# A change to a kernel

A Trainium2 kernel in raw Bass. Each change is traced through the code before it is run; then its result is given, and at the end why.

## The inputs

From the reference program:

~~~python
D_MODEL = 1024
BATCH = 1
SEQ = 512
DEPTH = 2
D_CONV = D_MODEL
CONV_WIDTH = 3
RET_HEADS = 4
RET_QK_DIM = 128
RET_V_DIM = 256
RET_QK = RET_HEADS * RET_QK_DIM
RET_V = RET_HEADS * RET_V_DIM
CHUNK = 128
ROPE_BASE = 10000.0
D_FF = 4 * D_MODEL
EPS = 1e-6
MAX_START = 1024
IN_SIZES = (D_CONV, D_CONV, D_CONV, RET_QK, RET_QK, RET_V, RET_V, D_MODEL, D_MODEL)
D_IN = 3 * D_CONV + 2 * RET_QK + 2 * RET_V + 2 * D_MODEL
DEPTH_2 = 1
GRID_W = 64
CTX_LEN = 256
N_MIXERS = 2
N_MOD = 6
NORM_EPS = 1e-6
NA_HEADS = 16
NA_HEAD_DIM = D_MODEL // NA_HEADS
NA_WIN_H = 8
NA_WIN_W = 16
HY_FILTER_WIDTH = 64
HY_EMB_DIM = 33
HY_BANDS = (HY_EMB_DIM - 1) // 2
HY_SHORT_WIDTH = 3
HY_DECAY_TARGET = 1e-2
HY_SHORT_DECAY_PCT = 0.3
HY_LONG_DECAY_PCT = 1.5
D_FF_2 = 2816
FFN_CONV_WIDTH = 3
_drawn_inputs = setup_inputs
def setup_inputs(seed=0):
    out = dict(first_inputs(seed))
    for name, value in second_inputs(seed + 1).items():
        if name != "x":
            out[name + "_2"] = value
    return out
def setup_inputs(seed=0):
    import zlib
    import numpy as np
    out = dict(_drawn_inputs(seed))
    spreads = {}
    factors = {'ret_norm': 6.576,
     'norm_final': 2.727,
     'l0_norm1_2': 7.842,
     'l0_na_q_gain_2': 8.0,
     'l0_na_k_gain_2': 8.0,
     'l0_na_rpb_2': 8.0,
     'l0_ffn_conv_b_2': 31.567,
     'l0_norm2_2': 8.0}
    for name, (base, spread) in spreads.items():
        noise = np.random.default_rng([zlib.crc32(name.encode()), seed]).standard_normal(out[name].shape)
        drawn = base * np.exp(spread * noise) if base else spread * noise
        out[name] = __import__('jax').numpy.asarray(drawn.astype(out[name].dtype))
    for name, factor in factors.items():
        out[name] = (out[name] * factor).astype(out[name].dtype)
    return out
~~~

## The kernel

This version passes the check below. Parts that the changes do not touch are left out, as marked.

~~~python
from contextlib import ExitStack
import numpy as np
import concourse.bass as bass
from concourse import mybir
F32 = mybir.dt.float32
F32R = mybir.dt.float32r
I32 = mybir.dt.int32
ACT = mybir.ActivationFunctionType
ALU = mybir.AluOpType
AX_X = mybir.AxisListType.X
P = 128
D = 1024
DT = D // P
S = 512
DEPTH = 2
EPS = 1e-6
RING = 4
BLK = DT * P
LOW_COLS = 2 * P
RH, RQK, RV = 4, 128, 256
TOK = S // P
ROPE_BASE = 10000.0
FF = 4 * D
FF_GROUPS = FF // D
V_WIDE = 512
V_TILES = D // V_WIDE
QK_JOBS = 2 * RH
V_JOBS = RH * RV // P
G_JOBS = RH * RV // P
PAIR_JOBS = 2 * DT
CONV_JOBS = 3 * DT
O_JOBS = DT
# ... lines 33 to 41 stand in the diff
LAYER_JOBS = JOB_FF + FF_GROUPS * FF_GROUP_JOBS
TILE_H = 0
TILE_V = TILE_H + DT
TILE_QK = TILE_V + V_JOBS
TILE_OG = TILE_QK + QK_JOBS
TILE_BZ = TILE_OG + DT
TILE_MIX = TILE_BZ + DT
TILE_H2 = TILE_MIX + DT
TILE_FF = TILE_H2 + DT
LAYER_TILES = TILE_FF + FF_GROUPS * DT
EV_G = 0
EV_RET = EV_G + G_JOBS
EV_MIX = EV_RET + DT
EV_LAYER = EV_MIX + DT
MOD_TILES = 6 * DT
MOD_LAYER = MOD_TILES // DEPTH
MOD_GROUP = MOD_LAYER // FF_GROUPS
MOD_CTX = 2 * DT * MOD_GROUP // MOD_TILES
MOD_REST = MOD_GROUP - MOD_CTX
# ... lines 61 to 63 left out
CTX = 256
# ... lines 65 to 104 left out
PAR_NORM1 = 0
PAR_NORM2 = PAR_NORM1 + DT
PAR_RET = PAR_NORM2 + DT
PAR_CONV = PAR_RET + DT
# ... lines 109 to 116 left out
PAR_BMOD = PAR_CB2 + FF2_T
PAR_BCTX = PAR_BMOD + 2 * MOD_TILES
PAR_FREQ = PAR_BCTX + 4 * DT
PAR_COND = PAR_FREQ + 1
PARAMS = -(-(PAR_COND + 2 * DT) // 8) * 8
HALF_PI = float(np.pi / 2)
PI_LOW = 3.1415925
INV_2PI = float(1.0 / (2.0 * np.pi))
TWO_PI_1 = 6.28125
TWO_PI_2 = 1.9350051879882812e-03
TWO_PI_3 = float(2 * np.pi - 6.28125 - 1.9350051879882812e-03)
ROUND_MAGIC = 12582912.0
def build(nc, x, ctx_in, weights, mod_weights, params, positions, decay, key_mask, rpb, block_ones, ident, out):
# ... lines 130 to 133 left out
    with ctx:
        sem = lambda name: ctx.enter_context(nc.semaphore(name))
        KB = 1024
        base = -(-nc.sbuf_base // 64) * 64
        def at(name, offset, shape, dt=F32):
            return nc.alloc_sbuf_tensor_at(name, [P, *shape], dt, offset=base + offset)
# ... lines 140 to 142 left out
        X = at("X", 0, [DT, S])
        H_hi, H_lo, Hf, Hlf = pair("H", 16 * KB)
        A_hi, A_lo, Af, Alf = pair("A", 48 * KB)
        B_hi, B_lo, Bf, Blf = pair("B", 80 * KB)
        C_hi, C_lo, Cf, Clf = pair("C", 112 * KB)
# ... lines 148 to 150 left out
        decay_sb = at("decay_sb", 192 * KB, [RH, S])
        rope = at("rope", 200 * KB, [2, S])
        par = at("par", 204 * KB, [PARAMS])
        ones = at("ones", 204 * KB + 4 * PARAMS, [P])
        mod = at("mod", 204 * KB + 4 * PARAMS + 512, [2 * MOD_TILES])
        cond = at("cond", 204 * KB + 4 * PARAMS + 512 + 8 * MOD_TILES, [DT, 2])
        eps = at("eps", 204 * KB + 4 * PARAMS + 512 + 8 * MOD_TILES + 64, [1])
        small = at("small", 204 * KB + 4 * PARAMS + 512 + 8 * MOD_TILES + 96, [8])
        mod_ctx = at("mod_ctx", 204 * KB + 4 * PARAMS + 512 + 8 * MOD_TILES + 320, [4 * DT])
# ... lines 160 to 165 stand in the diff
        SQUARES = (2, 0)
        ctx_acc = at("ctx_acc", 106 * KB, [MOD_CTX, P])
        mod_w = at("mod_w", 80 * KB, [MOD_GROUP, BLK])
        ST = at("ST", 112 * KB, [3, 2, S], F32R)
        st_tmp = at("st_tmp", 124 * KB, [2, S])
        V_hi = at("V_hi", 80 * KB, [TOK, RH * RV], F32R)
        V_lo = at("V_lo", 96 * KB, [TOK, RH * RV], F32R)
        z_pos = at("z_pos", 124 * KB, [S], I32)
# ... lines 174 to 202 left out
        gains = at("gains", 204 * KB + 4 * PARAMS + 512 + 8 * MOD_TILES + 128, [3 * DT + 8])
        stat = at("stat", 204 * KB + 4 * PARAMS + 512 + 8 * MOD_TILES + 256, [12])
        MIN, SUM, INV, IDLE = 0, 2, 4, 6
        CTX_BANK, SUM_BANK, SCORE_BANKS, TURN_BANK, OUT_BANK = 2, 3, (4, 5), 6, 7
# ... lines 207 to 213 stand in the diff
        jobs_done = sem("jobs_done")
        bank_free = sem("bank_free")
        tiles_ready = sem("tiles_ready")
        ev_ready = sem("ev_ready")
        ss_ready = sem("ss_ready")
        ms_ready = sem("ms_ready")
        rt_ready = sem("rt_ready")
# ... lines 221 to 224 left out
        pv_done = sem("pv_done")
        o_copied = sem("o_copied")
        var_ready = sem("var_ready")
        dev_ready = sem("dev_ready")
# ... lines 229 to 235 stand in the diff
        xn_squared = sem("xn_squared")
        par_loaded = sem("par_loaded")
        decay_loaded = sem("decay_loaded")
        angles_ready = sem("angles_ready")
# ... lines 240 to 275 left out
        def vector(which, m=0, who=0):
# ... lines 277 to 280 left out
        def all_of(which, who=0):
# ... lines 282 to 298 left out
        def _(sp):
# ... lines 300 to 329 left out
            for m in range(DT):
                sp.wait_ge(bank_free, ROUNDS * RING - DT + RING + m + 1)
# ... lines 332 to 374 left out
        def _(pe):
            def product(dst, w, xs, start, stop):
                for a, (l, r) in enumerate(((0, 0), (0, 1), (1, 0))):
                    mm = nc.tensor.matmul(dst, w[l], xs[r], start=start and a == 0, stop=stop and a == 2)
                return mm
            def job(n, q, hi, lo, tiles, kt=DT):
                pe.wait_ge(w_lo_ready, n + 1)
                pe.wait_ge(bank_free, n + 1)
                for k in range(kt):
                    if tiles is not None:
                        pe.wait_ge(tiles_ready, tiles + (k + 1))
# ... lines 386 to 396 stand in the diff
                if by_token:
                    for t in range(TOK):
                        nc.tensor.matmul(ps[:, TOKEN_BANK, 2 * t:2 * t + 2], E[:, SUMSQ, t * P:(t + 1) * P],
                                         ones[:, 0:2], start=True, stop=True)
                nc.tensor.matmul(ps[:, NORM_BANK, :], ones[:, :], E[:, SUMSQ, :], start=True,
                                 stop=True).then_inc(ms_ready, 1)
            def value_jobs(L, n0, tiles):
# ... lines 404 to 410 stand in the diff
                        pe.wait_ge(w_lo_ready, n0 + i * RING + (q + 1))
                        for kk in range(V_TILES):
                            k = q * V_TILES + kk
                            pe.wait_ge(tiles_ready, tiles + (k + 1))
                            for t in range(TOK):
                                mm = product(ps[:, i * TOK + t, :],
                                             (H_hi[:, k, t * P:(t + 1) * P], H_lo[:, k, t * P:(t + 1) * P]),
# ... lines 418 to 427 stand in the diff
                    product(ps[:, RET_BANKS[u % 3], 0:S - j * P], (A_hi[:, RH + h, k_tile], A_lo[:, RH + h, k_tile]),
                            (A_hi[:, h, j * P:S], A_lo[:, h, j * P:S]), True, True).then_inc(sc_ready, 1)
                def values(u):
                    h, j = divmod(u, TOK)
                    pe.wait_ge(st_ready, L * 16 + (u + 1))
                    if j == 0 and h >= 2:
                        pe.wait_ge(o_copied, L * RH + (h - 1))
                    n = S - j * P
                    for t in range(2):
                        v = slice((2 * h + t) * P, (2 * h + t + 1) * P)
                        mm = product(ps[:, O_BANKS[h % 2] + t, j * P:S], (V_hi[:, j, v], V_lo[:, j, v]),
                                     (ST[:, u % 3, 0, 0:n], ST[:, u % 3, 1, 0:n]), j == 0, j == TOK - 1)
                    mm.then_inc(pv_done, 1)
                def variance(h):
                    pe.wait_ge(o_copied, L * RH + (h + 1))
                    if h:
                        pe.wait_ge(dev_ready, L * RH + h)
                    nc.tensor.matmul(ps[:, VAR_BANK, :], ones[:, :], Alf[:, h, :], start=True, stop=False)
# ... lines 446 to 460 stand in the diff
            for L in range(DEPTH):
                n = L * LAYER_JOBS
# ... lines 463 to 477 stand in the diff
                            job(n + JOB_MIX + i * RING + q, q, H_hi, H_lo, tiles + TILE_H)
                        else:
                            job(n + JOB_MIX + i * RING + q, q, B_hi, B_lo, tiles + TILE_BZ)
                jobs(n + JOB_O, O_JOBS, A_hi, A_lo, tiles + TILE_MIX)
                for g in range(FF_GROUPS):
                    hi, lo = ((A_hi, A_lo), (C_hi, C_lo))[g % 2]
                    ng = n + JOB_FF + g * FF_GROUP_JOBS
                    if g == 0:
                        job(ng, 0, H_hi, H_lo, tiles + TILE_H2)
# ... lines 487 to 511 left out
            def dense(T, kind, first, last):
# ... lines 513 to 521 left out
                for k in range(first, last):
                    if T == 0 and kind == "k":
                        pe.wait_ge(tiles_ready, ATT_TILE + (k + 1))
# ... lines 525 to 543 left out
            def head_sums(T, kind):
                pe.wait_ge(sq_ready[kind], T + 1)
                if kind == "kc":
                    dst, src = ps[:, CTX_BANK, CTX:2 * CTX], sq_kc
                    pe.wait_ge(vt_ready, 2 * T)
                elif kind == "k":
                    dst, src = ps[:, SUM_BANK, :], sq_k
                    pe.wait_ge(v_ready, 2 * T)
                else:
                    dst, src = ps[:, SUM_BANK, :], sq_q
                    pe.wait_ge(root_ready["k"], T + 1)
                nc.tensor.matmul(dst, block_sb[:, :], src[:, :], start=True, stop=True).then_inc(sum_ready[kind], 1)
# ... lines 556 to 716 left out
            for g, kt in enumerate(FF2_GROUPS):
                hi, lo = ((A_hi, A_lo), (B_hi, B_lo))[g % 2]
# ... lines 719 to 723 left out
        def _(act):
            act.dma_start(par[:, :], params).then_inc(par_loaded, 16)
            act.dma_start(z_pos[:, :], positions).then_inc(par_loaded, 16)
            def ahead(r, q):
                s = (q + RING - 1) % RING
                m = r if q == 0 else r + 1
                if isinstance(m, int) and m >= ROUNDS:
                    return
                act.wait_ge(w_loaded[s], (m + 1) * 16)
                act.wait_ge(jobs_done, m * RING + (s + 1))
                nc.scalar.activation(w_hi[:, s, :], w_raw[:, s, :], ACT.Copy).then_inc(w_hi_ready, 1)
            def ahead_at(n):
                ahead(n // RING if n % RING == RING - 1 else n // RING - 1, (n + 1) % RING)
            def phase(r0, rounds, epilogue=None, per_body=1):
                with act.Fori(0, rounds // per_body) as i:
                    for s in range(per_body * RING):
                        r, q = r0 + i * per_body + s // RING, s % RING
                        ahead(r, q)
                        if epilogue is not None:
                            epilogue(r, i, s)
            def evacuate(r, q, func, dst):
                act.wait_ge(jobs_done, r * RING + (q + 1 + RING))
                nc.scalar.activation(dst, ps[:, q, :], func).then_inc(ev_ready, 1)
            def gate(r, s, src, dst):
                act.wait_ge(bank_free, r * RING + (s + 1 + RING))
                nc.scalar.activation(dst, src, ACT.Sigmoid).then_inc(ev_ready, 1)
            def gates(dst):
                def epilogue(r, i, s):
                    if s % 2 == 0:
                        gate(r, s, dst[:, s, :], dst[:, s, :])
                return epilogue
            def root(v, dst, by_token=False):
# ... lines 756 to 759 left out
                nc.scalar.activation(dst, ps[:, NORM_BANK, :], ACT.Sqrt, bias=eps[:, :],
                                     scale=1.0 / D).then_inc(rt_ready, 1)
            def stream_high(m, base, L):
                nc.scalar.activation(H_hi[:, m, :], X[:, m, :], ACT.Copy,
                                     scale=par[:, base + L * PAR_LAYER + m:base + L * PAR_LAYER + m + 1]).then_inc(h_high, 1)
            def stream_parts(n, m, base, L, last=False):
                act.wait_ge(bank_free, n + m + RING + 1)
# ... lines 767 to 777 left out
            def high_parts(v, shift):
                for m in range(DT):
                    act.wait_ge(h_scaled, v * DT + (m + 1))
                    nc.scalar.activation(H_hi[:, m, :], Hlf[:, m, :], ACT.Identity,
                                         bias=vector(shift, m)).then_inc(h_high, 1)
            act.wait_ge(par_loaded, 32)
            for j in range(X_PARTS):
                part = slice(j * X_PART, (j + 1) * X_PART)
                act.wait_ge(x_loaded[j], 16)
                for m in range(j * X_PART, (j + 1) * X_PART):
                    stream_high(m, PAR_NORM1, 0)
                if j < RING - 1:
                    first_high(j)
                nc.scalar.activation(Af[:, part, :], X[:, part, :], ACT.Square).then_inc(x_squared, 1)
            nc.scalar.activation(cond[:, :, :], par[:, PAR_COND:PAR_COND + 2 * DT], ACT.Sigmoid).then_inc(cond_sig, 1)
            act.dma_start(decay_sb[:, :, :], decay).then_inc(decay_loaded, 16)
            for L in range(DEPTH):
                r = L * (LAYER_JOBS // RING)
                norm_round(r + JOB_V // RING, 2 * L, True)
                if L == 0:
                    act.wait_ge(angles_ready, 1)
# ... lines 799 to 804 stand in the diff
                        nc.scalar.activation(Clf[:, 2 * h + t, :], ps[:, O_BANKS[h % 2] + t, :], ACT.Copy)
                        sq = nc.scalar.activation(Alf[:, h + RH * t, :], ps[:, O_BANKS[h % 2] + t, :], ACT.Square)
                    sq.then_inc(o_copied, 1)
# ... lines 808 to 817 stand in the diff
                    stream_parts(L * LAYER_JOBS + JOB_O, m, PAR_NORM2, L)
                for g in range(FF_GROUPS):
                    rg = r + (JOB_FF + g * FF_GROUP_JOBS) // RING
                    act.wait_ge(mod_used, L * FF_GROUPS + g + 1)
                    act.dma_start(mod_w[:, :, :], mod_weights[L * FF_GROUPS + g]).then_inc(mod_loaded, 16)
                    if g == 0:
                        norm_round(rg, 2 * L + 1)
                        phase(rg + 1, DT // RING - 1)
                    else:
                        phase(rg, DT // RING)
# ... lines 828 to 848 left out
            nc.scalar.activation(ctx_root[:, :], ps[:, MOD_BANK, 0:CTX], ACT.Sqrt, bias=eps[:, :],
                                 scale=1.0 / D).then_inc(ctx_rt_ready, 1)
# ... lines 851 to 862 left out
            def squares(T, kind):
                src, raw = projected(T, kind)
# ... lines 865 to 870 left out
                nc.scalar.activation(raw, src, ACT.Copy).then_inc(raw_copied[kind], 1)
# ... lines 872 to 947 left out
            for g, kt in enumerate(FF2_GROUPS):
                def gate(r, i, s):
                    if s % 2:
                        return
                    t = s // 2
                    act.wait_ge(jobs_done, r * RING + (s + 1 + RING))
                    nc.scalar.activation(gated[:, t, 1:S + 1], ps[:, s, :], ACT.Copy).then_inc(ev_ready, 1)
                    m = i * 2 + (m0 + t)
                    act.wait_ge(conv_ready, m + 1)
                    nc.scalar.activation(conv[:, t, :], conv[:, t, :], ACT.Gelu,
                                         bias=par[:, bass.ds(m + PAR_CB2, 1)]).then_inc(ev_ready, 1)
# ... lines 959 to 967 left out
        def _(dve):
            fence = dve.drain
            V = nc.vector
            def split(whole, hi, lo, ready=tiles_ready):
# ... lines 972 to 974 left out
                V.tensor_tensor(lo, whole, hi.bitcast(F32), ALU.subtract).then_inc(ready, 1)
            def column(base, L, m=0):
                return par[:, bass.ds(L * PAR_LAYER + m + base, 1)]
            def job_done(r, q):
                dve.wait_ge(jobs_done, r * RING + (q + 1 + RING))
# ... lines 980 to 986 left out
            def stream_low(v, m, gain):
                dve.wait_ge(h_high, v * DT + (m + 1))
                V.scalar_tensor_tensor(out=H_lo[:, m, :], in0=X[:, m, :], scalar=gain(m), in1=H_hi[:, m, :].bitcast(F32),
                                       op0=ALU.mult, op1=ALU.subtract).then_inc(tiles_ready, 1)
# ... lines 991 to 994 left out
            def add_to_stream(r, i, q):
                job_done(r, q)
                m = i * RING + q
                V.tensor_tensor(X[:, m, :], X[:, m, :], ps[:, q, :], ALU.add).then_inc(bank_free, 1)
            def finish_stream(v, m, gain, last=False):
                fence()
                if not last:
                    stream_low(v, m, gain)
                return stream_square(v, m)
            def invert_root(v, by_token=False):
                dve.wait_ge(rt_ready, v + 1)
                if by_token:
                    V.reciprocal(token_rstd[:, :], token_rstd[:, :])
# ... lines 1008 to 1014 stand in the diff
                fence()
# ... lines 1016 to 1054 stand in the diff
            pair_sum(0, 0, 4)
            fence()
            V.tensor_tensor(E[:, SUMSQ, :], Af[:, 0, :], Af[:, 1, :], ALU.add).then_inc(ss_ready, 1)
# ... lines 1058 to 1064 stand in the diff
                invert_root(2 * L, True)
                for i in range(V_JOBS // RING):
                    job_done(r + (JOB_V // RING + i), RING - 1)
                    for t in range(TOK):
                        bank = ps[:, i * TOK + t, :].rearrange("p (h v) -> p h v", v=RV)
                        V.tensor_reduce(small[:, 0:2], bank, AX_X, ALU.add)
# ... lines 1071 to 1073 left out
                        for h in range(2):
                            last = V.tensor_scalar(Cf[:, 0, h * RV:(h + 1) * RV], bank[:, h, :], small[:, 2 + h:3 + h],
                                                   token_rstd[:, 2 * t:2 * t + 1], ALU.add, ALU.mult)
                        if i == 0:
                            last.then_inc(bank_free, 2)
                        cols = slice(i * 512, (i + 1) * 512)
                        split(Cf[:, 0, :], V_hi[:, t, cols], V_lo[:, t, cols])
                    if i == 0:
                        dve.wait_ge(sines_ready, 2)
                        for a in range(2):
# ... lines 1084 to 1090 stand in the diff
                        V.tensor_tensor(Cf[:, 0, :], ps[:, q, :], turns[:, 0, :], ALU.mult)
                        V.tensor_tensor(Cf[half:P, 1, :], ps[0:half, q, :], turns[0:half, 1, :], ALU.mult)
# ... lines 1093 to 1101 stand in the diff
                    dve.wait_ge(sc_ready, L * (RH * TOK) + (u + 1))
                    if u >= 3:
# ... lines 1104 to 1112 stand in the diff
                        if m % 2 == 0:
# ... lines 1114 to 1135 stand in the diff
                        s = 3 * t
# ... lines 1137 to 1164 stand in the diff
                        gate_in(r + JOB_MIX // RING + i, q, Cf[:, q, :])
                        dve.wait_ge(ev_ready, L * EV_LAYER + i * 2 + (EV_MIX + q // 2 + 1))
                        job_done(r + JOB_MIX // RING + i, q + 1)
                        V.tensor_tensor(Cf[:, 4, :], Cf[:, q, :], ps[:, q + 1, :], ALU.mult).then_inc(bank_free, 1)
                        fence()
                        V.tensor_tensor(Alf[:, m, :], Cf[:, 4, :], Alf[:, m, :], ALU.add)
                        split(Alf[:, m, :], A_hi[:, m, :], A_lo[:, m, :])
                gain = lambda m: column(PAR_NORM2 + m, L)
# ... lines 1173 to 1178 left out
                def ff_up(rg, hi, lo, lo_f):
                    with dve.Fori(0, DT // RING) as i:
                        for q in range(RING):
                            m = i * RING + q
                            job_done(rg + i, q)
                            V.tensor_tensor(E[:, q % 2, :], ps[:, q, :], rstd[:, :], ALU.mult).then_inc(bank_free, 1)
# ... lines 1185 to 1214 left out
                for g in range(FF_GROUPS):
                    rg = r + (JOB_FF + g * FF_GROUP_JOBS) // RING
                    ff_up(rg, *((A_hi, A_lo, Alf) if g % 2 == 0 else (C_hi, C_lo, Clf)))
                    ff_down(rg + DT // RING, g)
                dve.wait_ge(mod_used, L * FF_GROUPS + (FF_GROUPS + 1))
                lanes = L * (2 * MOD_LAYER)
                V.tensor_tensor(mod[:, bass.ds(lanes, 2 * MOD_LAYER)], ps[:, MOD_BANK, 0:2 * MOD_LAYER],
# ... lines 1222 to 1228 stand in the diff
                return ap.rearrange("p (c r) -> p c r", r=GRID_H)
            for a, (which, who, gain) in enumerate(((SC1, 0, PAR_N1), (SC1, 1, PAR_N1), (SC2, 0, PAR_N2))):
                fence()
                tiles = MOD_CTX if which < 2 else MOD_REST
                V.scalar_tensor_tensor(out=gains[:, a * DT:(a + 1) * DT].rearrange("p (g s) -> p g s", s=tiles),
                                       in0=all_of(which, who), scalar=1.0,
                                       in1=par[:, gain:gain + DT].rearrange("p (g s) -> p g s", s=tiles),
                                       op0=ALU.add, op1=ALU.mult)
            V.tensor_scalar(gains[:, 3 * DT:3 * DT + 1], par[:, PAR_QG:PAR_QG + 1], -HD ** -0.5, None, ALU.mult)
            dve.wait_ge(rt_ready, 2 * DEPTH + 1)
# ... lines 1239 to 1250 left out
            V.tensor_reduce(ctx_sum[:, :], ctx_sq[:, :, :].rearrange("p k t -> p t k"), AX_X,
                            ALU.add).then_inc(ctx_ss_ready, 1)
            def adaptive(v, gain0, shift, columns_order):
                dve.wait_ge(rt_ready, v + 1)
                V.reciprocal(E[:, ROOT, :], E[:, ROOT, :])
                fence()
                def scaled(m):
                    src, rstd, dst = X[:, m, :], E[:, ROOT, :], Hlf[:, m, :]
                    if columns_order:
                        src, rstd, dst = by_column(src), by_column(rstd), in_columns(dst)
                    V.scalar_tensor_tensor(out=dst, in0=src, scalar=gains[:, gain0 + m:gain0 + m + 1], in1=rstd,
                                           op0=ALU.mult, op1=ALU.mult).then_inc(h_scaled, 1)
                def low(m):
                    dve.wait_ge(h_high, (v - 1) * DT + (m + 1))
                    V.scalar_tensor_tensor(out=H_lo[:, m, :], in0=Hlf[:, m, :], scalar=vector(shift, m),
                                           in1=H_hi[:, m, :].bitcast(F32), op0=ALU.add,
                                           op1=ALU.subtract).then_inc(tiles_ready, 1)
# ... lines 1268 to 1276 left out
            for m in range(DT + 1):
# ... lines 1278 to 1281 left out
                if m:
                    dve.wait_ge(hc_high, m)
                    V.scalar_tensor_tensor(out=HC_lo[:, m - 1, :], in0=HC_lo_f[:, m - 1, :],
                                           scalar=vector(SH1, m - 1, 1), in1=HC_hi[:, m - 1, :].bitcast(F32),
                                           op0=ALU.add, op1=ALU.subtract).then_inc(hc_ready, 1)
# ... lines 1287 to 1306 left out
            def item_split(T, kind):
                whole, hi, lo = item_parts(T, kind)
# ... lines 1309 to 1330 left out
            def values_turned(T, part):
                first, count = 4 * part, 4 - part
                dve.wait_ge(v_mm, 2 * T + part + 1)
                V.tensor_copy(v_sb[:, T % 2, first:first + count, :].rearrange("p a v -> p (a v)"),
                              ps[:, SUM_BANK, 0:count * P]).then_inc(v_ready, 1)
# ... lines 1336 to 1377 left out
            dve.sem_inc(bank_free, ATT_JOBS)
            for i in range(DT // RING):
                for q in range(RING):
                    m = i * RING + q
                    job_done(WO_ROUND + i, q)
                    V.scalar_tensor_tensor(out=by_column(X[:, m, :]), in0=in_columns(ps[:, q, :]), scalar=vector(G1, m),
                                           in1=by_column(X[:, m, :]), op0=ALU.mult, op1=ALU.add).then_inc(bank_free, 1)
# ... lines 1385 to 1390 left out
            for g, kt in enumerate(FF2_GROUPS):
                hi, lo, lo_f = ((A_hi, A_lo, Alf), (B_hi, B_lo, Blf))[g % 2]
                with dve.Fori(0, 2 * kt // RING) as i:
                    for t in range(2):
# ... lines 1395 to 1397 left out
                        dve.wait_ge(ev_ready, m * 2 + (ATT_EV + 1))
# ... lines 1399 to 1403 left out
                        V.scalar_tensor_tensor(out=conv[:, t, :], in0=gated[:, t, 2:S + 2], scalar=col(2),
                                               in1=conv[:, t, :], op0=ALU.mult, op1=ALU.add).then_inc(conv_ready, 1)
                        dve.wait_ge(ev_ready, m * 2 + (ATT_EV + 2))
                        job_done(r + i, 2 * t + 1)
                        k = i * 2 + t
                        V.tensor_tensor(lo_f[:, k, :], conv[:, t, :], ps[:, 2 * t + 1, :], ALU.mult).then_inc(bank_free, 2)
# ... lines 1410 to 1412 left out
                for i in range(DT // RING):
                    for q in range(RING):
                        m = i * RING + q
                        job_done(r + i, q)
                        add = V.scalar_tensor_tensor(out=X[:, m, :], in0=ps[:, q, :], scalar=vector(G2, m),
                                                     in1=X[:, m, :], op0=ALU.mult, op1=ALU.add)
                        add.then_inc(bank_free, 1)
                r += DT // RING
def tiles_of(w):
    k, m = w.shape
    return w.reshape(k // P, P, m // P, P).transpose(2, 1, 0, 3).reshape(m // P, P, k)
def columns(v):
    return np.ascontiguousarray(v.reshape(-1, P).T)
def hybrid_stream(w_in, w_conv_out, w_ret_out, w_o, w_up, w_down):
# ... lines 1427 to 1439 stand in the diff
    return np.concatenate(blocks)
def decay_table():
    log_gamma = np.log1p(-np.exp2(-5.0 - np.arange(RH)))
    rel = np.arange(S)[None, :] - np.arange(P)[:, None]
    t = np.where(rel >= 0, np.exp(log_gamma[:, None, None] * np.maximum(rel, 0)), 0.0) * RQK ** -0.5
    return np.ascontiguousarray(t.transpose(1, 0, 2).astype(np.float32))
def stream_of_features(x):
    return np.ascontiguousarray(x.T.reshape(-1, P, x.shape[0]).transpose(1, 0, 2))
def attention_stream(w_qkv, w_o, w_up, w_down):
    q, k, v = (tiles_of(w_qkv[:, i * D:(i + 1) * D]) for i in range(3))
    up = tiles_of(w_up)
    a, g = up[:FF2_T], up[FF2_T:]
    blocks = []
# ... lines 1453 to 1455 left out
    for kt in FF2_GROUPS:
# ... lines 1457 to 1491 left out
def kernel(**inputs):
# ... lines 1493 to 1495 left out
    blocks = [hybrid_stream(*(a[n][l] for n in ("w_in", "w_conv_out", "w_ret_out", "w_o", "w_up", "w_down")))
# ... lines 1497 to 1520 left out
~~~

## The check

Each version is built for the chip and then run in the instruction-level simulator with its race detector on. The run must end, and the outputs must be finite and agree with the reference within bounds. A version can fail by a data race, a semaphore race, a deadlock, NaN or inf, wrong values, a read of memory that it has not written, or a refusal by the build. The simulator fills memory that was never written with NaN and refuses most reads of bytes that still belong to an earlier tile.

## Change 1, to the kernel above

~~~diff
--- before.py
+++ after.py
@@ -33,9 +33,10 @@
 JOB_V = 0
 JOB_QK = JOB_V + V_JOBS
 JOB_G = JOB_QK + QK_JOBS
-JOB_RET = JOB_G + G_JOBS
-JOB_CONV = JOB_RET + PAIR_JOBS
-JOB_MIX = JOB_CONV + CONV_JOBS
+JOB_CONV = JOB_G + G_JOBS
+JOB_RET = JOB_CONV + CONV_JOBS
+JOB_MIX = JOB_RET + PAIR_JOBS
+EARLY_G = 2
 JOB_O = JOB_MIX + PAIR_JOBS
 JOB_FF = JOB_O + O_JOBS
 FF_GROUP_JOBS = 2 * DT
@@ -160,6 +161,7 @@
         rstd = at("rstd", 207 * KB, [S])
         rstd_sq = at("rstd_sq", 209 * KB, [S])
         token_rstd = at("token_rstd", 211 * KB, [2 * TOK])
+        early = at("early", 212 * KB, [2 * EARLY_G, S])
         turns = at("turns", 128 * KB, [2, S])
         E = at("E", 104 * KB, [4, S])
         ROOT, SUMSQ = 2, 3
@@ -207,7 +209,7 @@
         ps = ctx.enter_context(nc.psum_tensor("ps", [P, 8, 512], F32))
         NORM_BANK, MOD_BANK, TOKEN_BANK = 4, 5, 6
         RET_BANKS, VAR_BANK = (4, 5, 1), 0
-        O_BANKS = (6, 2)
+        O_BANKS = (2, 6)
         w_loaded = [sem(f"w_loaded{q}") for q in range(RING)]
         w_hi_ready = sem("w_hi_ready")
         w_lo_ready = sem("w_lo_ready")
@@ -229,7 +231,7 @@
         x_loaded = [sem(f"x_loaded{j}") for j in range(X_PARTS)]
         x_squared = sem("x_squared")
         sq_done = sem("sq_done")
-        rstd_ready = sem("rstd_ready")
+        mod_read = sem("mod_read")
         ctx_loaded = sem("ctx_loaded")
         ctx_squared = sem("ctx_squared")
         xn_ready = sem("xn_ready")
@@ -386,11 +388,9 @@
                     mm = product(ps[:, q, :], (w_hi[:, q, k * P:(k + 1) * P], w_lo[:, q, k * P:(k + 1) * P]),
                                  (hi[:, k, :], lo[:, k, :]), k == 0, k == kt - 1)
                 mm.then_inc(jobs_done, 1)
-            def jobs(n0, count, hi, lo, tiles, kt=DT, before=None):
+            def jobs(n0, count, hi, lo, tiles, kt=DT):
                 with pe.Fori(0, count // RING) as i:
                     for q in range(RING):
-                        if before is not None and q == 0:
-                            pe.wait_ge(*before)
                         job(n0 + i * RING + q, q, hi, lo, tiles, kt)
             def norm_sum(v, by_token=False):
                 pe.wait_ge(ss_ready, v + 1)
@@ -404,7 +404,9 @@
                 pe.wait_ge(bank_free, n0 + RING)
                 for i in range(V_JOBS // RING):
                     if i == 1:
-                        pe.wait_ge(rstd_ready, L + 1)
+                        pe.wait_ge(rt_ready, 2 * L + 1)
+                        if L:
+                            pe.wait_ge(mod_read, L)
                     for q in range(RING):
                         if i == 0 and q == 2:
                             norm_sum(2 * L, True)
@@ -418,10 +420,15 @@
                                              [w[:, q, kk * V_WIDE:(kk + 1) * V_WIDE] for w in (w_hi, w_lo)],
                                              k == 0, k == DT - 1)
                         mm.then_inc(jobs_done, 1)
-            def attention(L):
-                pe.wait_ge(tiles_ready, L * LAYER_TILES + TILE_OG)
+            def attention(L, n):
+                def g_job(m):
+                    job(n + JOB_G + m, m % RING, H_hi, H_lo, L * LAYER_TILES + TILE_H)
                 def scores(u):
                     h, j = divmod(u, TOK)
+                    if j == 0:
+                        pe.wait_ge(tiles_ready, L * LAYER_TILES + TILE_QK + 2 * (h + 1))
+                    if u == 2:
+                        pe.wait_ge(bank_free, n + JOB_G + EARLY_G + RING)
                     if u >= 3:
                         pe.wait_ge(st_ready, L * 16 + (u - 2))
                     k_tile = slice(j * P, (j + 1) * P)
@@ -446,15 +453,23 @@
                     nc.tensor.matmul(ps[:, VAR_BANK, :], ones[:, :], Alf[:, RH + h, :], start=False,
                                      stop=True).then_inc(var_ready, 1)
                 units = RH * TOK
+                g_job(0)
                 scores(0)
                 scores(1)
+                g_job(1)
                 for u in range(units):
                     if u + 2 < units:
                         scores(u + 2)
                     values(u)
                     if u % TOK == 1 and u > TOK:
                         variance(u // TOK - 1)
+                pe.wait_ge(o_copied, L * RH + (RH - 1))
+                g_job(2)
                 variance(RH - 1)
+                g_job(3)
+                pe.wait_ge(dev_ready, L * RH + RH)
+                for m in range(4, G_JOBS):
+                    g_job(m)
             pe.sem_inc(jobs_done, RING)
             pe.sem_inc(bank_free, RING)
             pe.sem_inc(mod_used, 1)
@@ -463,15 +478,14 @@
                 tiles = L * LAYER_TILES
                 value_jobs(L, n + JOB_V, tiles + TILE_H)
                 jobs(n + JOB_QK, QK_JOBS, H_hi, H_lo, tiles + TILE_H)
-                attention(L)
-                jobs(n + JOB_G, G_JOBS, H_hi, H_lo, tiles + TILE_H, before=(dev_ready, L * RH + RH))
+                attention(L, n)
+                jobs(n + JOB_CONV, CONV_JOBS, H_hi, H_lo, tiles + TILE_H)
                 with pe.Fori(0, PAIR_JOBS // RING) as i:
                     for q in range(RING):
                         if q % 2 == 0:
                             job(n + JOB_RET + i * RING + q, q, H_hi, H_lo, tiles + TILE_H)
                         else:
                             job(n + JOB_RET + i * RING + q, q, C_hi, C_lo, tiles + TILE_OG)
-                jobs(n + JOB_CONV, CONV_JOBS, H_hi, H_lo, tiles + TILE_H)
                 with pe.Fori(0, PAIR_JOBS // RING) as i:
                     for q in range(RING):
                         if q % 2 == 0:
@@ -799,6 +813,9 @@
                     nc.scalar.activation(rope[:, 0, :], Cf[:, 4, :], ACT.Sin).then_inc(sines_ready, 1)
                     nc.scalar.activation(rope[:, 1, :], Cf[:, 5, :], ACT.Sin).then_inc(sines_ready, 1)
                 phase(r + JOB_V // RING + 1, (V_JOBS + QK_JOBS) // RING - 1)
+                for m in range(EARLY_G):
+                    ahead(r + JOB_G // RING, m)
+                    gate(r + JOB_G // RING, m, early[:, m, :], early[:, EARLY_G + m, :])
                 for h in range(RH):
                     act.wait_ge(pv_done, L * (RH * TOK) + TOK * (h + 1))
                     for t in range(2):
@@ -808,10 +825,11 @@
                     act.wait_ge(var_ready, L * RH + (h + 1))
                     nc.scalar.activation(Af[:, h, :], ps[:, VAR_BANK, :], ACT.Sqrt, bias=eps[:, :],
                                          scale=1.0 / RV).then_inc(dev_ready, 1)
-                phase(r + JOB_G // RING, G_JOBS // RING,
-                      lambda r, i, s: gate(r, s, Bf[:, s, :], Bf[:, 4 + s % 2, :]))
-                phase(r + JOB_RET // RING, PAIR_JOBS // RING, gates(Bf))
+                for m in range(EARLY_G, G_JOBS):
+                    ahead(r + (JOB_G + m) // RING, m % RING)
+                    gate(r + (JOB_G + m) // RING, m % RING, Bf[:, m % RING, :], Bf[:, 4 + m % 2, :])
                 phase(r + JOB_CONV // RING, CONV_JOBS // RING)
+                phase(r + JOB_RET // RING, PAIR_JOBS // RING, gates(Af))
                 phase(r + JOB_MIX // RING, PAIR_JOBS // RING, gates(Cf))
                 for m in range(O_JOBS):
                     ahead(r + (JOB_O + m) // RING, m % RING)
@@ -1008,7 +1026,7 @@
                 V.reciprocal(rstd[:, :], rstd[:, :])
                 fence()
                 if by_token:
-                    V.tensor_tensor(rstd_sq[:, :], rstd[:, :], rstd[:, :], ALU.mult).then_inc(rstd_ready, 1)
+                    V.tensor_tensor(rstd_sq[:, :], rstd[:, :], rstd[:, :], ALU.mult)
             V.memset(ones[:, :], 1.0)
             V.memset(eps[:, :], EPS)
             def add_square(m):
@@ -1016,39 +1034,50 @@
                 if m == 0:
                     return V.tensor_copy(E[:, SUMSQ, :], Hf[:, 0, :])
                 return V.tensor_tensor(E[:, SUMSQ, :], E[:, SUMSQ, :], Hf[:, m, :], ALU.add)
+            def rope_angles(which):
+                if which == 0:
+                    V.tensor_copy(Cf[:, 0, :], z_pos[:, :])
+                    fence()
+                    V.tensor_scalar(Cf[:, 0, :], Cf[:, 0, :], par[:, PAR_FREQ:PAR_FREQ + 1], None, ALU.mult)
+                shift = (0.25, 0.0)[which]
+                fence()
+                V.tensor_scalar(Cf[:, 1, :], Cf[:, 0, :], INV_2PI, shift, ALU.mult, ALU.add)
+                fence()
+                V.tensor_scalar(Cf[:, 1, :], Cf[:, 1, :], ROUND_MAGIC, None, ALU.add)
+                fence()
+                V.tensor_scalar(Cf[:, 1, :], Cf[:, 1, :], -ROUND_MAGIC, None, ALU.add)
+                fence()
+                V.scalar_tensor_tensor(out=Cf[:, 2, :], in0=Cf[:, 1, :], scalar=-TWO_PI_1, in1=Cf[:, 0, :],
+                                       op0=ALU.mult, op1=ALU.add)
+                fence()
+                V.scalar_tensor_tensor(out=Cf[:, 3, :], in0=Cf[:, 1, :], scalar=-TWO_PI_2, in1=Cf[:, 2, :],
+                                       op0=ALU.mult, op1=ALU.add)
+                fence()
+                V.scalar_tensor_tensor(out=Cf[:, 2, :], in0=Cf[:, 1, :], scalar=-TWO_PI_3, in1=Cf[:, 3, :],
+                                       op0=ALU.mult, op1=ALU.add)
+                fence()
+                if which == 0:
+                    V.tensor_scalar(Cf[:, 2, :], Cf[:, 2, :], HALF_PI, None, ALU.add)
+                    fence()
+                V.tensor_scalar(Cf[:, 4 + which, :], Cf[:, 2, :], PI_LOW, -PI_LOW, ALU.min, ALU.max)
+                if which == 1:
+                    fence()
+                    V.tensor_scalar(Cf[P // 2:P, 5, :], Cf[P // 2:P, 5, :], -1.0, None, ALU.mult).then_inc(angles_ready, 1)
+            pair_sum = lambda dst, a, b: V.tensor_tensor(Af[:, dst:dst + 2, :], Af[:, a:a + 2, :], Af[:, b:b + 2, :], ALU.add)
+            first_gain = lambda m: column(PAR_NORM1 + m, 0)
             dve.wait_ge(par_loaded, 32)
-            for m in range(DT):
-                stream_low(0, m, lambda m: column(PAR_NORM1 + m, 0))
-            def rope_angles():
-                V.tensor_copy(Cf[:, 0, :], z_pos[:, :])
-                fence()
-                V.tensor_scalar(Cf[:, 0, :], Cf[:, 0, :], par[:, PAR_FREQ:PAR_FREQ + 1], None, ALU.mult)
-                for which, shift in ((0, 0.25), (1, 0.0)):
-                    fence()
-                    V.tensor_scalar(Cf[:, 1, :], Cf[:, 0, :], INV_2PI, shift, ALU.mult, ALU.add)
-                    fence()
-                    V.tensor_scalar(Cf[:, 1, :], Cf[:, 1, :], ROUND_MAGIC, None, ALU.add)
-                    fence()
-                    V.tensor_scalar(Cf[:, 1, :], Cf[:, 1, :], -ROUND_MAGIC, None, ALU.add)
-                    fence()
-                    V.scalar_tensor_tensor(out=Cf[:, 2, :], in0=Cf[:, 1, :], scalar=-TWO_PI_1, in1=Cf[:, 0, :],
-                                           op0=ALU.mult, op1=ALU.add)
-                    fence()
-                    V.scalar_tensor_tensor(out=Cf[:, 3, :], in0=Cf[:, 1, :], scalar=-TWO_PI_2, in1=Cf[:, 2, :],
-                                           op0=ALU.mult, op1=ALU.add)
-                    fence()
-                    V.scalar_tensor_tensor(out=Cf[:, 2, :], in0=Cf[:, 1, :], scalar=-TWO_PI_3, in1=Cf[:, 3, :],
-                                           op0=ALU.mult, op1=ALU.add)
-                    fence()
-                    if which == 0:
-                        V.tensor_scalar(Cf[:, 2, :], Cf[:, 2, :], HALF_PI, None, ALU.add)
-                        fence()
-                    V.tensor_scalar(Cf[:, 4 + which, :], Cf[:, 2, :], PI_LOW, -PI_LOW, ALU.min, ALU.max)
-                fence()
-                V.tensor_scalar(Cf[P // 2:P, 5, :], Cf[P // 2:P, 5, :], -1.0, None, ALU.mult).then_inc(angles_ready, 1)
-            pair_sum = lambda dst, a, b: V.tensor_tensor(Af[:, dst:dst + 2, :], Af[:, a:a + 2, :], Af[:, b:b + 2, :], ALU.add)
+            stream_low(0, 0, first_gain)
+            stream_low(0, 1, first_gain)
+            rope_angles(0)
+            stream_low(0, 2, first_gain)
+            stream_low(0, 3, first_gain)
+            rope_angles(1)
+            stream_low(0, 4, first_gain)
+            stream_low(0, 5, first_gain)
             dve.wait_ge(x_squared, 2)
             pair_sum(0, 0, 2)
+            stream_low(0, 6, first_gain)
+            stream_low(0, 7, first_gain)
             dve.wait_ge(x_squared, X_PARTS)
             pair_sum(4, 4, 6)
             fence()
@@ -1058,7 +1087,6 @@
             for L in range(DEPTH):
                 r = L * (LAYER_JOBS // RING)
                 if L == 0:
-                    rope_angles()
                     dve.wait_ge(cond_sig, 1)
                     V.tensor_tensor(cond[:, :, :].rearrange("p k c -> p (k c)"), cond[:, :, :].rearrange("p k c -> p (k c)"),
                                     par[:, PAR_COND:PAR_COND + 2 * DT], ALU.mult)
@@ -1084,7 +1112,10 @@
                             V.tensor_tensor(turns[:, a, :], rope[:, a, :], rstd[:, :], ALU.mult)
                 fence()
                 dve.wait_ge(decay_loaded, 16)
-                with dve.Fori(0, QK_JOBS // RING) as i:
+                def gate_in(r, q, dst):
+                    job_done(r, q)
+                    V.tensor_tensor(dst, ps[:, q, :], rstd[:, :], ALU.mult).then_inc(bank_free, 1)
+                for i in range(QK_JOBS // RING):
                     for q in range(RING):
                         job_done(r + JOB_QK // RING + i, q)
                         half = P // 2
@@ -1093,9 +1124,11 @@
                         V.tensor_tensor(Cf[0:half, 1, :], ps[half:P, q, :], turns[half:P, 1, :],
                                         ALU.mult).then_inc(bank_free, 1)
                         fence()
-                        m = i * RING + q
+                        m = (q % 2) * RH + (i * RING + q) // 2
                         V.tensor_tensor(Alf[:, m, :], Cf[:, 0, :], Cf[:, 1, :], ALU.add)
                         split(Alf[:, m, :], A_hi[:, m, :], A_lo[:, m, :])
+                for m in range(EARLY_G):
+                    gate_in(r + JOB_G // RING, m, early[:, m, :])
                 for u in range(RH * TOK):
                     h, j = divmod(u, TOK)
                     n = S - j * P
@@ -1104,9 +1137,6 @@
                         dve.wait_ge(pv_done, L * (RH * TOK) + (u - 2))
                     V.tensor_tensor(st_tmp[:, u % 2, 0:n], ps[:, RET_BANKS[u % 3], 0:n], decay_sb[:, h, 0:n], ALU.mult)
                     split(st_tmp[:, u % 2, 0:n], ST[:, u % 3, 0, 0:n], ST[:, u % 3, 1, 0:n], st_ready)
-                def gate_in(r, q, dst):
-                    job_done(r, q)
-                    V.tensor_tensor(dst, ps[:, q, :], rstd[:, :], ALU.mult).then_inc(bank_free, 1)
                 for i in range(G_JOBS // RING):
                     for q in range(RING):
                         m = i * RING + q
@@ -1114,22 +1144,19 @@
                             dve.wait_ge(dev_ready, L * RH + (m // 2 + 1))
                             V.reciprocal(Af[:, m // 2, :], Af[:, m // 2, :])
                             fence()
-                        gate_in(r + JOB_G // RING + i, q, Bf[:, q, :])
+                        raw, gate = Bf[:, q, :], Bf[:, 4 + q % 2, :]
+                        if m < EARLY_G:
+                            raw, gate = early[:, m, :], early[:, EARLY_G + m, :]
+                        else:
+                            gate_in(r + JOB_G // RING + i, q, raw)
                         V.scalar_tensor_tensor(out=Bf[:, 6, :], in0=Clf[:, m, :], scalar=column(PAR_RET + m, L),
                                                in1=Af[:, m // 2, :], op0=ALU.mult, op1=ALU.mult)
                         fence()
-                        V.tensor_tensor(Bf[:, 6, :], Bf[:, q, :], Bf[:, 6, :], ALU.mult)
+                        V.tensor_tensor(Bf[:, 6, :], raw, Bf[:, 6, :], ALU.mult)
                         fence()
                         dve.wait_ge(ev_ready, L * EV_LAYER + (EV_G + m + 1))
-                        V.tensor_tensor(Clf[:, m, :], Bf[:, 4 + q % 2, :], Bf[:, 6, :], ALU.mult)
+                        V.tensor_tensor(Clf[:, m, :], gate, Bf[:, 6, :], ALU.mult)
                         split(Clf[:, m, :], C_hi[:, m, :], C_lo[:, m, :])
-                with dve.Fori(0, PAIR_JOBS // RING) as i:
-                    for q in range(0, RING, 2):
-                        gate_in(r + JOB_RET // RING + i, q, Bf[:, q, :])
-                        dve.wait_ge(ev_ready, L * EV_LAYER + i * 2 + (EV_RET + q // 2 + 1))
-                        job_done(r + JOB_RET // RING + i, q + 1)
-                        V.tensor_tensor(Alf[:, i * 2 + q // 2, :], Bf[:, q, :], ps[:, q + 1, :],
-                                        ALU.mult).then_inc(bank_free, 1)
                 V.memset(z[:, :, 0:2], 0.0)
                 with dve.Fori(0, DT // RING) as i:
                     for t in range(RING):
@@ -1137,28 +1164,35 @@
                         rs = lambda s: r + JOB_CONV // RING + i * 3 + s // RING
                         m = i * RING + t
                         job_done(rs(s), s % RING)
-                        V.tensor_tensor(Cf[:, 0, :], ps[:, s % RING, :], rstd_sq[:, :], ALU.mult).then_inc(bank_free, 1)
+                        V.tensor_tensor(Af[:, 3, :], ps[:, s % RING, :], rstd_sq[:, :], ALU.mult).then_inc(bank_free, 1)
                         fence()
                         job_done(rs(s + 1), (s + 1) % RING)
-                        V.tensor_tensor(z[:, t % 2, 2:S + 2], Cf[:, 0, :], ps[:, (s + 1) % RING, :],
+                        V.tensor_tensor(z[:, t % 2, 2:S + 2], Af[:, 3, :], ps[:, (s + 1) % RING, :],
                                         ALU.mult).then_inc(bank_free, 1)
                         fence()
-                        V.tensor_scalar(Cf[:, 4, :], z[:, t % 2, 2:S + 2], column(PAR_CONV + 2 * DT, L, m), None, ALU.mult)
+                        V.tensor_scalar(Af[:, 4, :], z[:, t % 2, 2:S + 2], column(PAR_CONV + 2 * DT, L, m), None, ALU.mult)
                         fence()
-                        V.scalar_tensor_tensor(out=Cf[:, 5, :], in0=z[:, t % 2, 1:S + 1],
-                                               scalar=column(PAR_CONV + DT, L, m), in1=Cf[:, 4, :],
+                        V.scalar_tensor_tensor(out=Af[:, 5, :], in0=z[:, t % 2, 1:S + 1],
+                                               scalar=column(PAR_CONV + DT, L, m), in1=Af[:, 4, :],
                                                op0=ALU.mult, op1=ALU.add)
                         fence()
-                        V.scalar_tensor_tensor(out=Cf[:, 4, :], in0=z[:, t % 2, 0:S],
-                                               scalar=column(PAR_CONV, L, m), in1=Cf[:, 5, :],
+                        V.scalar_tensor_tensor(out=Af[:, 4, :], in0=z[:, t % 2, 0:S],
+                                               scalar=column(PAR_CONV, L, m), in1=Af[:, 5, :],
                                                op0=ALU.mult, op1=ALU.add)
                         fence()
-                        V.tensor_tensor(Cf[:, 4, :], Cf[:, 4, :], rstd[:, :], ALU.mult)
+                        V.tensor_tensor(Af[:, 4, :], Af[:, 4, :], rstd[:, :], ALU.mult)
                         fence()
                         job_done(rs(s + 2), (s + 2) % RING)
-                        V.tensor_tensor(Blf[:, m, :], Cf[:, 4, :], ps[:, (s + 2) % RING, :],
+                        V.tensor_tensor(Blf[:, m, :], Af[:, 4, :], ps[:, (s + 2) % RING, :],
                                         ALU.mult).then_inc(bank_free, 1)
                         split(Blf[:, m, :], B_hi[:, m, :], B_lo[:, m, :])
+                with dve.Fori(0, PAIR_JOBS // RING) as i:
+                    for q in range(0, RING, 2):
+                        gate_in(r + JOB_RET // RING + i, q, Af[:, q, :])
+                        dve.wait_ge(ev_ready, L * EV_LAYER + i * 2 + (EV_RET + q // 2 + 1))
+                        job_done(r + JOB_RET // RING + i, q + 1)
+                        V.tensor_tensor(Alf[:, i * 2 + q // 2, :], Af[:, q, :], ps[:, q + 1, :],
+                                        ALU.mult).then_inc(bank_free, 1)
                 with dve.Fori(0, PAIR_JOBS // RING) as i:
                     for q in range(0, RING, 2):
                         m = i * 2 + q // 2
@@ -1222,7 +1256,7 @@
                                 par[:, bass.ds(lanes + PAR_BMOD, 2 * MOD_LAYER)], ALU.add)
                 lanes = L * (2 * DT)
                 V.tensor_tensor(mod_ctx[:, bass.ds(lanes, 2 * DT)], ps[:, MOD_BANK, 2 * MOD_LAYER:2 * MOD_LAYER + 2 * DT],
-                                par[:, bass.ds(lanes + PAR_BCTX, 2 * DT)], ALU.add)
+                                par[:, bass.ds(lanes + PAR_BCTX, 2 * DT)], ALU.add).then_inc(mod_read, 1)
             def by_column(ap):
                 return ap.rearrange("p (r c) -> p c r", c=GRID_W)
             def in_columns(ap):
@@ -1427,13 +1461,13 @@
     t = tiles_of(w_in)
     conv_b, conv_c, conv_u = t[0:DT], t[DT:2 * DT], t[2 * DT:3 * DT]
     at = 3 * DT
-    qk = t[at:at + QK_JOBS]
+    qk = t[at:at + QK_JOBS].reshape(2, RH, P, D).transpose(1, 0, 2, 3).reshape(QK_JOBS, P, D)
     v = w_in[:, (at + QK_JOBS) * P:(at + QK_JOBS + V_JOBS) * P]
     v = v.reshape(-1, V_TILES, P, V_JOBS * P // V_WIDE, V_WIDE).transpose(3, 0, 2, 1, 4).reshape(-1, P, D)
     g = t[at + QK_JOBS + V_JOBS:at + QK_JOBS + V_JOBS + G_JOBS]
     gate_a, gate_b = t[-2 * DT:-DT], t[-DT:]
     both = lambda *parts: np.stack(parts, 1).reshape(-1, P, D)
-    blocks = [v, qk, g, both(gate_b, tiles_of(w_ret_out)), both(conv_c, conv_u, conv_b),
+    blocks = [v, qk, g, both(conv_c, conv_u, conv_b), both(gate_b, tiles_of(w_ret_out)),
               both(gate_a, tiles_of(w_conv_out)), tiles_of(w_o)]
     for i in range(FF_GROUPS):
         blocks += [tiles_of(w_up[:, i * D:(i + 1) * D]), tiles_of(w_down[i * D:(i + 1) * D])]
~~~

### Trace

1. Hunks in order.
- Job order becomes V, QK, G, CONV, RET, MIX; `EARLY_G = 2` is new.
- `early` is `[4, 512]` F32 at 212 KB.
- `O_BANKS` becomes (2, 6).
- `rstd_ready` goes and `mod_read` comes.
- `before` is dropped from `jobs`.
- `value_jobs` waits `rt_ready` and `mod_read`.
- `attention(L, n)` issues the G jobs itself, waits for Q/K per head, and adds waits on `bank_free`, `o_copied` and `dev_ready`.
- PE now runs CONV before RET.
- ACT gates two early jobs before the heads; RET gates move to `Af`.
- DVE: rope angles are spread among the first `stream_low` calls; QK tiles are indexed `m = (q % 2) * RH + (i * RING + q) // 2`; early gates come before the score units; G uses `early` for m < 2; conv scratch moves from `Cf` to `Af[:, 3..5]`; the RET loop follows conv.
- Host: QK weights are interleaved by head, and conv precedes ret.

2. Space. `early` occupies base+212 KB to base+220 KB, above `token_rstd` (211 KB plus 32 bytes). The page on SBUF gives 224 KiB of active memory per partition. `nc.sbuf_base` is not printed, so the total cannot be formed; the old top already stood above 211 KB. No printed buffer overlaps it.

3. Start-up on DVE. `par_loaded >= 32` precedes `rope_angles(0)`, so `z_pos` is loaded. `Cf[:, 0]` survives for which = 1, and every dependent step has a `fence()`. Part 0 writes `Cf[:, 4]` and part 1 writes `Cf[:, 5]`, then increments `angles_ready` once. ACT waits for that only after its first `norm_round`, and the ACT lines shown before it wait on nothing that follows the angles on DVE. `pair_sum(0, 0, 2)` and `(4, 4, 6)` still precede the fenced `pair_sum(0, 0, 4)`. This closes.

4. `rstd_ready` removed. V round i = 1 writes banks 4 to 7. ACT reads NORM_BANK 4 before `rt_ready` reaches 2L+1. DVE's read of MOD_BANK 5 at the end of layer L-1 is covered by `mod_read`, put on the later of the two reads. The token read in `root` stands in lines left out.

5. Q/K order. The host gives q0, k0, q1, k1 and so on. Job 0 goes to m = 0, job 1 to m = 4, job 2 to m = 1, job 7 to m = 7. `TILE_QK + 2 * (h + 1)` thus covers `A[:, h]` and `A[:, RH + h]`. It also follows all V reads of banks 4 to 7 in DVE order, so `scores(0)` in bank 4 is safe.

6. Banks and possible deadlock, with JOB_G = 16. `g_job(0)` needs `bank_free >= n+17`, thus frees through job 12. `g_job(1)` needs them through job 13. `scores(2)` writes bank 1 and waits n+22, which is all 18 jobs freed, g0 and g1 included. DVE frees those two in `gate_in(..., early)` right after QK and before any score unit. `values(0)` in banks 2 and 3 comes after `scores(2)`. The variance in bank 0 is later still. `g_job(2)` and `g_job(3)` use banks 2 and 3, last held by head 2; `o_copied >= L*4+3` covers that. `g_job(4)` in bank 0 waits for all four `dev_ready`. Bank 1 was last read by DVE at u = 14, and `values(15)` waited `st_ready` 16. No bank fault shows.

7. Weights ahead of PE. `ahead(G, 0)` prepares job 19 and needs jobs through 15; `ahead(G, 1)` prepares job 20 and needs job 16. Both precede the heads on ACT, and `g_job(2)`'s weights come from the last QK round. ACT's `ahead(G, 2)` comes after the heads and serves `g_job(5)`. No cycle appears.

8. `ev_ready` counts. The early gates give 1 and 2, G gives 3 to 8, RET 9 to 16 and MIX 17 to 24. Only G, RET and MIX epilogues increment in that stretch, so the order of the constants is kept.

9. What did the old G loop wait for at m = 0? It ran `gate_in`, hence `job_done` of G job 0, and PE issued that job only after `before=(dev_ready, L * RH + RH)`. So every `values` matmul had completed before DVE wrote `Bf` or `C_hi`. Now for m = 0 and 1 the loop skips `gate_in`. The remaining waits are `dev_ready >= L*4+1` (head 0's root, after `variance(0)` at u = 5) and `ev_ready >= L*EV_LAYER+1` or `+2`, which ACT raised before the heads. DVE's last score unit, u = 15, waited `sc_ready` 16 and `pv_done >= L*16+13`. So `values(13)`, `values(14)` and `values(15)` may still be pending.

10. Does `Bf[:, 6, :]` at m = 0 hit a live V? It lies at 92 to 94 KB, which is `V_hi[:, 3, 0:512]`, heads 0 and 1. Their last read is `values(7)`, and `pv_done` 13 covers that. The write is safe.

11. Does `split(Clf[:, m, :], C_hi[:, m, :], C_lo[:, m, :])` hit a live ST? Which half of C lies at 112 KB must be settled first. ACT fills the tiles of `Clf` for heads 0 to 2 head by head while ST at 112 KB is in use, so `Clf`/`C_lo` must be the half at 128 KB and `C_hi` the half at 112 KB. Then `C_hi[:, 0, :]` is 112 to 114 KB, the bytes of `ST[:, 0, 0, :]`, and `C_hi[:, 1, :]` is 114 to 116 KB, `ST[:, 0, 1, :]`. Unit 15 uses slot 15 % 3 = 0 with n = 128: `values(15)` reads `ST[:, 0, 0, 0:128]` and `ST[:, 0, 1, 0:128]`, the first 512 bytes of each.

12. Is there any order between that PE read and the DVE write? DVE's chain after producing u = 15 is the `dev_ready` wait for head 0, reciprocal, multiplies, the `ev_ready` wait, then the split. None of these follows `values(15)`. The `dev_ready >= L*4+2` wait comes only at m = 2, and so does the first `job_done`, for `g_job(2)`, which PE issues after all values. So m = 0 and m = 1 both write under a PE read with nothing between. The architecture page of the Trainium skill says that engines run in parallel and that unsynchronised access to the same memory is a real hazard. Several DVE operations usually give PE time, but that is timing, not order.

13. Remaining places. m = 2 writes `C_hi[:, 2]`, slot 1, after `g_job(2)`; it closes, since PE matmuls complete in program order. Conv scratch `Af[:, 3..5]` follows the last G use of `Af[:, 3]` on DVE. RET's `Af[:, 0]` and `Af[:, 2]` are free by then. C now has to survive conv, and the address of `z` stands in lines left out, so that point stays open.

14. Weighing. Banks, counts and job order hold. The fault is the write of `C_hi[:, 0]` and `C_hi[:, 1]` over ST slot 0, unordered with `values(15)`, in layer 0 already and on every schedule as far as ordering goes. The race detector should report it before any value is compared. Second in rank are the open places of `z` and of the SBUF top. The forecast is a data race.

Verdict before the run: it fails with a data race (chance of passing: 14 in 100).

### Result

The version failed with a data race.

~~~text
RaceCondition: Single-core race (core 0)
WRITE(C_hi_62) without proper synchronization with prior op READ(ST_86) which is PE instruction #587, but this WRITE is only synchronized with PE instructions through #567.
Prior Instruction I-1270 :  PE Matmult out=[dt.float32@ps_set+3968:[[4096, 128], [1, 128]]] in=[dt.float32r@ST_86_set:[[3072, 128], [1, 128]], dt.float32r@V_lo_89_set+3968:[[4096, 128], [1, 128]]] start_tensor_calc=False stop_tensor_calc=True tile_size=(128, 128) tile_position=(0, 0)  update:S[pv_done]++1
Current Instruction I-12213 : DVE TensorCopy out=[dt.float32r@C_hi_62_set:[[4096, 128], [1, 512]]] in=[dt.float32@C_lo_f_65_set:[[4096, 128], [1, 512]]] 
~~~

## Trying a fix

Steps 11 and 12 found it: the DVE write of C_hi_62, offset 0, is m = 0; PE #587 reads ST_86, its V_lo_89+3968 being the last tile of `values(15)`. Sync stops at #567. DVE needs all sixteen `pv_done` before either early split.

~~~diff
--- before.py
+++ after.py
@@ -1138,4 +1138,5 @@
                     V.tensor_tensor(st_tmp[:, u % 2, 0:n], ps[:, RET_BANKS[u % 3], 0:n], decay_sb[:, h, 0:n], ALU.mult)
                     split(st_tmp[:, u % 2, 0:n], ST[:, u % 3, 0, 0:n], ST[:, u % 3, 1, 0:n], st_ready)
+                dve.wait_ge(pv_done, (L + 1) * (RH * TOK))
                 for i in range(G_JOBS // RING):
                     for q in range(RING):
~~~

The sixteenth `pv_done` of layer L comes from the very matmul named, so both early splits now follow every read of ST and V. `values(15)` needs `st_ready` 16, already raised by DVE, and copies and roots from ACT, which wait on nothing later in DVE, so no cycle appears. The remaining risk is a hidden second fault: the left-out address of `z` against C, which must now survive conv, or left-out weight and `root` code. Chance of passing: 84 in 100.

The patched version passed the check.

The run confirms that the wait ends the reported race and brings no deadlock or wrong values; the patched version was not run on a chip. It cures the fault, and both early splits are covered. Standing before the loop, it also holds back head 0's reciprocal and the first `Bf[:, 6, :]` products, which the reported race does not involve. Step 10 shows the write of `Bf[:, 6, :]` to be safe without it; the reciprocal rewrites in place what ACT wrote before `dev_ready`. The hunks of the change were not tested singly.

## Why change 1 failed

The deciding rule is from the Trainium skill's architecture page: engines run in parallel, and unsynchronised access to the same memory is a real hazard. Before the change, every trip's `gate_in` waited for a G job that PE issued only after `before=(dev_ready, L * RH + RH)`, so every `values` was complete. With the change, the first two trips skip that wait, so a chip could feed gated output into the retention product; this was not run on a chip.

The trace in hindsight. The forecast was right. Steps 9 to 12 decided it, and they hold: the lost `gate_in` wait, then `C_hi[:, 0]` over `ST` slot 0 against a pending `values(15)`. After `scores(15)` PE issues 6 + 2 + 6 + 6 = 20 matmuls up to the end of `values(15)`, which is the distance between the message's two PE numbers, so its synchronised point bears out step 9.

Step 11 placed `C_hi` at 112 KB by inference, because the lines that define `pair` are left out; the message confirms the overlap. Step 4 left the token read open and step 13 the address of `z`, both in left-out lines. The patched version keeps those lines and the `early` buffer of step 2, and the simulator objected to none of them; that says nothing about the chip. The trace's write at m = 1 is cured by the same wait.

To carry over. When work is hoisted so that a consumer loop's first trips skip a wait on a later job, list every buffer whose reuse that wait also protected, and check the last reader of each aliased region against the waits that remain.
